# Hybrid transformer block: state-space scan, windowed attention, output projection, feed-forward layer

A Trainium2 kernel in Tile, and a series of changes to it. Each change is traced through the code, then its result is given.

The kernel normalises the input, projects it, runs a chunked state-space scan as matmuls over 32 groups, and computes windowed attention over eight query blocks with two key-value heads. Most large matmuls split each float32 operand into a high and a low part and sum three products in PSUM (`mm3`). All large SBUF tiles come from one pool with `bufs=1`, so each tag is a single slot that passes from tile to tile, while eight PSUM banks are handed out by rotating helpers such as `abank` and `mbank` or named directly. Dependencies between engines are tracked per tile and bank; `pe.pin(True)` additionally fixes the order of the tensor-engine instructions, and `tc.issue_after` places others behind a chosen instruction. `proj` adds both branches, scaled by `g1`, onto the residual tiles `x`.

## The inputs

The reference program's inputs, by name, type and shape:

~~~text
x: float32 [1, 1024, 1024]
c: float32 [1, 1024]
w_mod: float32 [1, 1024, 6144]
b_mod: float32 [1, 6144]
norm1_w: float32 [1, 1024]
w_in: float32 [1, 1024, 1280]
lam_re: float32 [1, 32, 64]
lam_im: float32 [1, 32, 64]
log_dt: float32 [1, 32]
ssm_b_re: float32 [1, 32, 64, 16]
ssm_b_im: float32 [1, 32, 64, 16]
ssm_c_re: float32 [1, 32, 16, 64]
ssm_c_im: float32 [1, 32, 16, 64]
ssm_d: float32 [1, 512]
w_glu: float32 [1, 512, 512]
b_glu: float32 [1, 512]
q_norm_w: float32 [1, 64]
k_norm_w: float32 [1, 64]
rel_bias: float32 [32, 8]
sinks: float32 [1, 8]
out_norm_ssm: float32 [1, 512]
out_norm_attn: float32 [1, 512]
w_out: float32 [1, 1024, 1024]
norm2_w: float32 [1, 1024]
w_up: float32 [1, 1024, 5632]
conv_w: float32 [1, 3, 5632]
conv_b: float32 [1, 5632]
w_down: float32 [1, 2816, 1024]
~~~

## The kernel

This version passes the check below. Parts that the changes do not touch are left out, as marked.

~~~python
import itertools
import math
from contextlib import ExitStack, contextmanager
import concourse.bass as bass
import concourse.tile as tile
from concourse import mybir
from concourse._compat import with_exitstack
F32 = mybir.dt.float32
F32R = mybir.dt.float32r
I32 = mybir.dt.int32
AF = mybir.ActivationFunctionType
ALU = mybir.AluOpType
ADD, SUB, MUL, MAX, MIN = ALU.add, ALU.subtract, ALU.mult, ALU.max, ALU.min
L = 1024
D = 1024
NG, NP, NH = 32, 64, 16
T = 8
NC_ = L // T
DH = 64
FFT = 22
VW = 383
SMALL = {}
_off = 0
for _n, _w in (
    ("lam_re", 32), ("lam_im", 32), ("log_dt", 32), ("sgn", 1), ("nsgn", 1), ("neg", 1), ("eps", 1), ("sink", 8),
    ("b_mod", 48), ("n1w", 8), ("n2w", 8), ("b_glu", 4), ("conv_w", 132), ("conv_b", 44),
    ("ons", 4), ("ona", 4), ("qw", 1), ("kw", 1), ("dskip", 8), ("eye16", 16), ("mod16", 16),
):
    SMALL[_n] = (_off, _w)
    _off += _w
NSMALL = _off
PICK = {
    "EI": "a", "EK": "a", "EP": "avavavavavavavavavavavavavvaav", "ET": "a", "EU": "avaaavaa", "EV": "a", "EW": "a",
    "EZ": "av", "NS0": "a", "NS1": "aav", "PM": "pppvppppp", "QH": "a", "ZH": "v", "YB": "67566556",
}
MOD_AT = (12, 14, 15, 13, 10, 12, 14, 12, 14, 10, 13, 15, 15, 15, 15, 12)
def pick(name, i):
    return PICK[name][i % len(PICK[name])]
LN2 = math.log(2.0)
LN2_HI = 0.693359375
LN2_LO = LN2 - LN2_HI
MAGIC = 12582912.0
TP1 = 6.28125
# ... lines 44 to 47 left out
PI_LO = 3.1415925
@with_exitstack
def hymba_kernel(ctx, tc, xT, c, wmod, wu, wkvq, small, consts, relb, pq, wglu, wout, wup, wdn, out):
    nc = tc.nc
    pool = ctx.enter_context(tc.tile_pool(name="sb", bufs=1))
    pp = ctx.enter_context(tc.tile_pool(name="ps", bufs=1, space=bass.MemoryType.PSUM))
    dp = ctx.enter_context(tc.tile_pool(name="dr", bufs=1, space=bass.MemoryType.DRAM))
    bank = [pp.tile([128, 512], F32, name=f"bk{i}") for i in range(8)]
    SIZES = {"HA": 2048, "HB": 2048, "S16": 4128, "XQ": 4096}
    def new(tag, dt=F32):
        return pool.tile([128, SIZES.get(tag, 1024)], dt, tag=tag, name="t" + tag)
    class RT:
        def __init__(self, ap):
            self.r = ap
            self.f = ap.bitcast(F32)
        def __getitem__(self, key):
            return RT(self.r[key])
    def newr(tag):
        return RT(new(tag, F32R))
    vec, act, pol, sync = nc.vector, nc.scalar, nc.gpsimd, nc.sync
    class PE:
        def __init__(self):
            self.pinned, self.last = False, None
        def issue(self, f, a, k):
            if not self.pinned:
                return f(*a, **k)
            with (tc.issue_after(self.last) if self.last is not None else ExitStack()):
                i = f(*a, **k)
            self.last = i.ins
            return i
        def matmul(self, *a, **k):
            return self.issue(nc.tensor.matmul, a, k)
        def transpose(self, *a, **k):
            return self.issue(nc.tensor.transpose, a, k)
        @contextmanager
        def pin(self, on):
            was, self.pinned = self.pinned, on
            yield
            self.pinned = was
    pe = PE()
    def tt(eng, o, a, b, op):
        return eng.tensor_tensor(out=o, in0=a, in1=b, op=op)
    def ts(o, a, s1, op0, s2=None, op1=None):
        if s2 is None:
            vec.tensor_scalar(out=o, in0=a, scalar1=s1, scalar2=None, op0=op0)
        else:
            vec.tensor_scalar(out=o, in0=a, scalar1=s1, scalar2=s2, op0=op0, op1=op1)
    def stt(o, a, s, b, op0, op1):
        return vec.scalar_tensor_tensor(out=o, in0=a, scalar=s, in1=b, op0=op0, op1=op1)
    ENG = {"v": vec, "p": pol, "a": act}
    def cpy(e, o, i):
        if e == "a":
            act.copy(o, i)
        else:
            ENG[e].tensor_copy(out=o, in_=i)
    def split(x, src, hi_eng="a", lo_eng="v"):
        hi, lo = x
        cpy(hi_eng, hi.r, src)
        tt(ENG[lo_eng], lo.r, src, hi.f, SUB)
    def mm3(o, a, b, start, stop, chain=False):
        pe.matmul(o, a[0].r, b[0].r, start=start, stop=False, skip_group_check=chain)
        pe.matmul(o, a[0].r, b[1].r, start=False, stop=False, skip_group_check=chain)
        pe.matmul(o, a[1].r, b[0].r, start=False, stop=stop, skip_group_check=chain)
    def sl(x, cols):
        return x[0][:, cols], x[1][:, cols]
    def gh(ap):
        return ap.rearrange("p (g h) -> p g h", h=16)
    def half(t):
        return t[:, 0:512], t[:, 512:1024]
    sm = pool.tile([128, NSMALL], F32, name="sm")
    sync.dma_start(out=sm, in_=small)
    def S(name, j=0, n=None):
        o, w = SMALL[name]
        return sm[:, o + j:o + (w if n is None else j + n)]
    cn = pool.tile([128, 384], F32, name="cn")
    ident, ones, bdiag = cn[:, 0:128], cn[:, 128:256], cn[:, 256:384]
    early = new("S16")
    cact = new("X7")
    sync.dma_start(out=cact, in_=c.partition_broadcast(128))
    act.activation(out=cact, in_=cact, func=AF.Silu)
    cad = dp.tile([1024], F32, name="cad")
    sync.dma_start(out=cad, in_=cact[0:1, :])
    mod = pool.tile([128, 48], F32, name="mod")
    mods = pool.tile([128, 16], F32, name="mods")
    def emit_mod(j, st, ca):
        sync.dma_start(out=st, in_=wmod[j])
        vec.tensor_tensor_reduce(
            out=st, in0=st, in1=ca, scale=1.0, scalar=S("b_mod", j, 1), op0=MUL, op1=ADD,
            accum_out=mod[:, j:j + 1],
        )
    eps = S("eps")
    def rsqrt_mean(o, t_, ps, n):
        act.activation(out=o, in_=ps, func=AF.Abs_reciprocal_sqrt, scale=1.0 / n, bias=eps)
        act.activation(out=t_, in_=o, func=AF.Square, scale=math.sqrt(0.5 / n))
        stt(t_, ps, n * 1e-6, t_, ADD, MUL)
        stt(o, t_, -1.5, o, ADD, MUL)
    ab, na = [0], [3]
    def abank():
        ab[0] = (ab[0] + 1) % na[0]
        return bank[4 + ab[0]]
    sb_ = [0]
    def sbank():
        sb_[0] = (sb_[0] + 1) % 3
        return bank[5 + sb_[0]]
    mb = [0]
    def mbank():
        mb[0] = (mb[0] + 1) % 4
        return bank[mb[0]]
    evc = {}
    def evac(o, i, key):
        evc[key] = evc.get(key, -1) + 1
        cpy(pick("E" + key, evc[key]), o, i)
    def xtiles():
        xq = new("XQ")
        return [xq[:, k * 1024:(k + 1) * 1024] for k in range(4)] + [new(f"X{k}") for k in range(4, 8)]
    Bu = pool.tile([128, 32], F32, name="Bu")
    n1s = pool.tile([128, 8], F32, name="n1s")
    ts(n1s, S("n1w"), -1.0, MUL)
    hT, wus = [], []
    for k in range(8):
        if k < 2:
            t_ = newr(("HA", "HB")[k])
            hT.append((t_[:, 0:1024], t_[:, 1024:2048]))
        else:
            hT.append((newr(f"H{2 * k}"), newr(f"H{2 * k + 1}")))
    wux = newr("XQ")
    jt = new("A12")[:, 0:512]
    xs = [new("X4"), new("X5"), new("X6"), early[:, 3072:4096]]
    wst = None
    for k in range(8):
        xk = xs[k % 4]
        sync.dma_start(out=xk, in_=xT[k])
        emit_mod(8 + k, early[:, (k % 3) * 1024:(k % 3 + 1) * 1024], cact)
        if k % 2 == 0:
            wst = new(("W0", "A10")[k // 2 % 2])
            sync.dma_start(out=wst, in_=wu[k // 2])
        w = half(newr(f"U{k}") if k < 4 else wux[:, (k - 4) * 1024:(k - 3) * 1024])
        wus.append(w)
        split(w, wst[:, (k % 2) * 512:(k % 2) * 512 + 512])
        stt(mods[:, k:k + 1], mod[:, 8 + k:9 + k], 1.0, n1s[:, k:k + 1], ADD, MUL)
        hi, lo = hT[k]
        act.activation(out=hi.r, in_=xk, func=AF.Identity, scale=mods[:, k:k + 1])
        stt(lo.r, xk, mods[:, k:k + 1], hi.f, MUL, SUB)
        sq = new(("A11", "A1")[k % 2])
        act.activation(out=sq, in_=xk, func=AF.Square)
        if k == 0:
            sync.dma_start(out=cn, in_=consts[:, 0:384])
        for h in range(2):
            pe.matmul(bank[6 + h], ones, sq[:, h * 512:h * 512 + 512], start=(k == 0), stop=(k == 7))
        if k == 1:
            Q12, P12, Bs_t = new("W1"), new("U5"), new("U4")
            sync.dma_start(out=Q12, in_=pq[0])
            sync.dma_start(out=P12, in_=pq[1])
        for j in range(6):
            mm3(bank[j], sl(hT[k], slice(j, 1024, T)), w, k == 0, k == 7)
    rstd = new("X6")
    rc = pool.tile([128, 8], F32, name="rc")
    rtmp = new("A11")
    for h in range(2):
        hs = slice(h * 512, h * 512 + 512)
        rsqrt_mean(rstd[:, hs], rtmp[:, hs], bank[6 + h], D)
    for j in range(T):
        pe.matmul(bank[7][:, j:j + 1], rstd[0:1, j:1024:T], ones[0:1, 0:1], start=True, stop=True)
    act.copy(rc, bank[7][:, 0:8])
    U = new("S16")[:, 0:4096]
    Uv = U.rearrange("p (g d h) -> p g d h", d=8, h=16)
    def u_out(j, b):
        if pick("EU", j) == "a":
            act.activation(out=Uv[:, :, 7 - j, :], in_=gh(b), func=AF.Identity, scale=rc[:, j:j + 1])
        else:
            ts(Uv[:, :, 7 - j, :], gh(b), rc[:, j:j + 1], MUL)
    for j in range(6):
        u_out(j, bank[j])
    for j, b in ((6, bank[6]), (7, bank[0])):
        for k in range(8):
            mm3(b, sl(hT[k], slice(j, 1024, T)), wus[k], k == 0, k == 7)
        u_out(j, b)
    mst = [new("X4"), new("X5"), new("A9")]
    for k in range(8):
        emit_mod(k, mst[k % 3], cact)
    shs = pool.tile([128, 16], F32R, name="shs")
    shr = RT(shs.rearrange("p (k s) -> p k s", s=2))
    act.copy(shr.r[:, :, 0], mod[:, 0:8])
    tt(vec, shr.r[:, :, 1], mod[:, 0:8], shr.f[:, :, 0], SUB)
    def shift_u():
        b = mbank()
        for k in range(8):
            s_ = [shs[:, 2 * k + i:2 * k + i + 1].to_broadcast([128, 128]) for i in range(2)]
            pe.matmul(b, s_[0], wus[k][0].r, start=(k == 0), stop=False)
            pe.matmul(b, s_[0], wus[k][1].r, start=False, stop=False)
            pe.matmul(b, s_[1], wus[k][0].r, start=False, stop=(k == 7))
        tmp = new("A11")[:, 0:512]
        tt(vec, gh(tmp), gh(b), S("mod16").rearrange("p (o h) -> p o h", o=1).to_broadcast([128, 32, 16]), MUL)
        vec.tensor_reduce(out=Bu, in_=gh(tmp), axis=mybir.AxisListType.X, op=ADD)
    Q1, Q2 = Q12[:, 0:512], Q12[:, 512:1024]
    P1, P2 = P12[:, 0:512], P12[:, 512:1024]
    Bbt = pool.tile([128, 528], F32, name="Bbt")
    vec.memset(Bbt[:, 512:528], 0.0)
    Bb, Bsw, s5 = Bbt[:, 0:512], Bs_t[:, 0:512], Bs_t[:, 512:1024]
    V = [s5[:, i * 32:(i + 1) * 32] for i in range(12)]
    pwt = s5[:, 384:512]
    PWr = pool.tile([128, 288], F32, name="PWr").rearrange("p (g d) -> p g d", d=9)
    PWi = pool.tile([128, 288], F32, name="PWi").rearrange("p (g d) -> p g d", d=9)
    def dexp(o, x_, n_, r, p):
        ts(n_, x_, 1.0 / LN2, MUL, MAGIC, ADD)
        ts(n_, n_, -MAGIC, ADD)
        stt(r, n_, -LN2_HI, x_, MUL, ADD)
        stt(r, n_, -LN2_LO, r, MUL, ADD)
        ts(p, r, 1.0 / 5040.0, MUL)
        for q in (720.0, 120.0, 24.0, 6.0, 2.0, 1.0):
            stt(p, p, 1.0 / q, r, ADD, MUL)
        ts(n_, n_, 127.0, MIN, -127.0, MAX)
        ts(n_, n_, 127.0, ADD, 8388608.0, MUL)
        vec.tensor_copy(out=r.bitcast(I32), in_=n_)
        stt(o, p, 1.0, r, ADD, MUL)
    lr, dt, mag, th, sn, cs = V[0:6]
    ts(lr, S("lam_re"), -1e-4, MIN)
# ... lines 265 to 269 left out
    def trig(o, quarter):
        n_, r = V[6], V[7]
        if quarter:
            ts(n_, th, 1.0 / (2 * math.pi), MUL, 0.25, ADD)
            ts(n_, n_, MAGIC, ADD)
        else:
            ts(n_, th, 1.0 / (2 * math.pi), MUL, MAGIC, ADD)
# ... lines 277 to 306 left out
    tt(vec, fi, fi, den, MUL)
    def cpow(dst, n, src, by):
        o = pwt[:, 0:32 * n].rearrange("p (g d) -> p g d", d=n)
        xr, xi = PWr[:, :, src:src + n], PWi[:, :, src:src + n]
        yr = PWr[:, :, by:by + 1].to_broadcast([128, 32, n])
        yi = PWi[:, :, by:by + 1].to_broadcast([128, 32, n])
        dr, di = PWr[:, :, dst:dst + n], PWi[:, :, dst:dst + n]
        tt(vec, dr, xr, yr, MUL)
        tt(vec, o, xi, yi, MUL)
        tt(vec, dr, dr, o, SUB)
        tt(vec, di, xr, yi, MUL)
        tt(vec, o, xi, yr, MUL)
        tt(vec, di, di, o, ADD)
# ... lines 320 to 322 left out
    def bg(v):
        return v.rearrange("p (g o) -> p g o", o=1).to_broadcast([128, 32, 16])
    f2, t2 = V[0], V[1]
    ts(t0, fi, S("nsgn"), MUL)
    ts(f2, fr, S("nsgn"), MUL)
    ts(t2, fi, -1.0, MUL)
    tt(vec, gh(Bb), gh(Q1), bg(fr), MUL)
    tt(vec, gh(jt), gh(Q2), bg(t0), MUL)
    tt(vec, Bb, Bb, jt, ADD)
    tt(vec, gh(Bsw), gh(Q2), bg(f2), MUL)
    tt(vec, gh(jt), gh(Q1), bg(t2), MUL)
    tt(vec, Bsw, Bsw, jt, ADD)
    act.activation(out=P1, in_=P1, func=AF.Identity, scale=S("sgn"))
    act.activation(out=P2, in_=P2, func=AF.Identity, scale=S("neg"))
    def outer(eng, o, tmp, g0, ng, nd, u, v):
        o = o.rearrange("p (g d h) -> p g d h", d=nd, h=16)
        tmp = tmp.rearrange("p (g d h) -> p g d h", d=nd, h=16)
        shp = [128, ng, nd, 16]
        def bx(w_):
            return gh(w_)[:, g0:g0 + ng, :].rearrange("p g (o h) -> p g o h", o=1).to_broadcast(shp)
        def by(w_):
            return w_[:, g0:g0 + ng, 0:nd].rearrange("p g (d o) -> p g d o", o=1).to_broadcast(shp)
        tt(eng, o, bx(u), by(PWr), MUL)
        tt(eng, tmp, bx(v), by(PWi), MUL)
        tt(eng, o, o, tmp, ADD)
    IB = [new(f"A{5 + i}") for i in range(4)]
    hp = ctx.enter_context(ExitStack())
    hp.enter_context(tc.high_priority(0))
    for i in range(4):
        tmp = new("A10") if i == 3 else IB[i + 1]
        outer(vec, IB[i], tmp, 8 * i, 8, 8, Bb, Bsw)
    hp.close()
    CAt = [new(f"A{i}") for i in range(5)]
    for i in range(4):
        outer(vec, CAt[i][:, 0:1008], CAt[i + 1][:, 0:1008], 7 * i, 7, 9, P1, P2)
    for q in range(2):
        outer(vec, CAt[4][:, q * 288:(q + 1) * 288], CAt[4][:, 600:888], 28 + 2 * q, 2, 9, P1, P2)
    def CA(g):
        return CAt[g // 7][:, (g % 7) * 144:(g % 7 + 1) * 144]
    sA, sB = new("X4"), new("X5")
    scr = [(sA[:, 0:512], sB[:, 0:512]), (sA[:, 512:1024], sB[:, 512:1024])]
    kq = pool.tile([128, 1], F32, name="kq")
    stt(kq, S("qw"), 0.125, S("kw"), MUL, MUL)
    kk = newr("XQ")
    KH, KL = [kk[:, 0:1024], kk[:, 1024:2048]], [kk[:, 2048:3072], kk[:, 3072:4096]]
    vtok = new("A11")
    qx = new("X7")
    qn = []
    bcol = pool.tile([128, 6], F32, name="bcol")
    brow = pool.tile([2, 128 * 2], F32, name="brow")
    def head_w(t):
        wst = new("W0")
        sync.dma_start(out=wst, in_=wkvq[t])
        w = (newr(f"U{2 * (t % 2)}"), newr(f"U{2 * (t % 2) + 1}"))
        split(w, wst)
        if t >= 2:
            qn.append(new(("W1", "U4", "U5")[t - 2]) if t < 5 else qx)
        b, b2, r = abank(), abank(), brow[:, (t % 2) * 128:(t % 2 + 1) * 128]
        for k in range(8):
# ... lines 382 to 384 left out
        vec.tensor_copy(out=r, in_=b[0:2, 0:128])
        with pe.pin(False):
            pe.matmul(b2[:, 0:1], r, ones[0:2, 0:1], start=True, stop=True)
        vec.tensor_copy(out=bcol[:, t:t + 1], in_=b2[:, 0:1])
        return w
    def head_mm(b, w, k, hs):
        mm3(b, sl(w, slice(k * 128, k * 128 + 128)), sl(hT[k], hs), k == 0, k == 7)
    def head_out(t, h, b):
        hs = slice(h * 512, h * 512 + 512)
        dst = (qx if t < 2 else qn[t - 2])[:, hs]
        bc = bcol[:, t:t + 1]
        tt(vec, dst, b, rstd[:, hs], MUL)
# ... lines 397 to 409 left out
        if t == 0:
            ts(dst, dst, kq, MUL)
            for kv in range(2):
                p0, p1 = slice(kv * 64, kv * 64 + 64), slice(64 - kv * 64, 128 - kv * 64)
                kh, kl = KH[kv][:, hs], KL[kv][:, hs]
                act.copy(kh.r[p0, :], dst[p0, :])
                act.copy(kh.r[p1, :], dst[p0, :])
                tt(vec, kl.r[p0, :], dst[p0, :], kh.f[p0, :], SUB)
                vec.tensor_copy(out=kl.r[p1, :], in_=kl.f[p0, :])
    halves = [slice(0, 512), slice(512, 1024)]
    def head(t):
        w = head_w(t)
        yield
        for h in range(2):
            b = mbank()
            for k in range(8):
                head_mm(b, w, k, halves[h])
                if k == 7:
                    with pe.pin(False):
                        head_out(t, h, b)
                yield
    pst = ExitStack()
    pst.enter_context(pe.pin(True))
    shift_u()
    h0 = itertools.chain(*[head(t) for t in range(4)])
    next(h0)
    WJt = [new(f"A{9 + i}") for i in range(4)]
    def emit_wj(i):
        b = abank()
        for q in range(4):
            g = 4 * i + q
            pe.transpose(b[:, q * 128:(q + 1) * 128], IB[g // 8][:, (g % 8) * 128:(g % 8 + 1) * 128], ident)
        evac(WJt[i // 2][:, (i % 2) * 512:(i % 2 + 1) * 512], b, "W")
    UTt = [None] * 4
    def emit_ut(i):
        if i % 2 == 0:
            UTt[i // 2] = new(f"A{5 + i // 2}")
        b = abank()
        for q in range(4):
            g = 4 * i + q
            pe.transpose(b[:, q * 128:(q + 1) * 128], U[:, g * 128:(g + 1) * 128], ident)
        v4 = [a_.rearrange("p (g c) -> p g c", g=4) for a_ in (UTt[i // 2][:, (i % 2) * 512:(i % 2 + 1) * 512], b)]
        tt(vec, v4[0], v4[1], Bu[:, 4 * i:4 * i + 4].rearrange("p (g o) -> p g o", o=1).to_broadcast([128, 4, 128]), ADD)
    for i0, n_ in ((0, 4), (4, 2), (6, 2)):
        for i in range(i0, i0 + n_):
            emit_wj(i)
        for i in range(i0, i0 + n_):
            emit_ut(i)
    def UT(g):
        return UTt[g // 8][:, (g % 8) * 128:(g % 8 + 1) * 128]
    def WJ(g):
        return WJt[g // 8][:, (g % 8) * 128:(g % 8 + 1) * 128]
    scan = new("S16")
    SR = scan[:, 0:2064].rearrange("p (g c) -> p g c", c=129)
    SI = scan[:, 2064:4128].rearrange("p (g c) -> p g c", c=129)
    for i in range(4):
        br_, bi_ = abank(), abank()
        for q in range(4):
            for par in range(2):
                g = 2 * (4 * i + q) + par
                ps = slice(par * 64, par * 64 + 64)
                pe.matmul(br_[ps, q * 128:(q + 1) * 128], WJ(g)[:, 0:64], UT(g), start=True, stop=True)
                pe.matmul(bi_[ps, q * 128:(q + 1) * 128], WJ(g)[:, 64:128], UT(g), start=True, stop=True)
        next(h0)
        evac(SR[:, 4 * i:4 * i + 4, 1:129], br_.rearrange("p (g c) -> p g c", c=128), "I")
        if i != 1:
            next(h0)
        evac(SI[:, 4 * i:4 * i + 4, 1:129], bi_.rearrange("p (g c) -> p g c", c=128), "I")
    vec.memset(SR[:, :, 0:1], 0.0)
    vec.memset(SI[:, :, 0:1], 0.0)
    pst.close()
    em, mid = new("A9"), new("A10")
    rb = em[0:32, 128:136]
    mask = em[:, 256:384]
    vd = dp.tile([8, 128 * VW], F32, name="vd")
    vdv = vd.rearrange("h (p v) -> p h v", v=VW)
    sync.dma_start(out=em[0:32, 0:128], in_=consts[0:32, 384:512])
    sync.dma_start(out=rb, in_=relb)
    pol.memset(mask, -1e30)
    kd = dp.tile([16, 32, 240], F32, name="kd")
    kz = em[0:16, 512:624]
    pol.memset(kz, 0.0)
    sync.dma_start(out=kd[:, :, 0:112], in_=kz.rearrange("p (o x) -> p o x", o=1).to_broadcast([16, 32, 112]))
    rbk = [abank(), abank()]
    for h in range(8):
        pe.matmul(rbk[h // 4][:, (h % 4) * 128:(h % 4 + 1) * 128], rb[:, h:h + 1].to_broadcast([32, 128]),
                  em[0:32, 0:128], start=True, stop=True)
    for j in range(2):
        act.copy(mid[:, j * 512:(j + 1) * 512], rbk[j])
    mk = mask.rearrange("p (o v) -> p o v", o=1)
    sync.dma_start(out=vdv[:, :, 0:128], in_=mk.to_broadcast([128, 8, 128]))
    sync.dma_start(out=vdv[:, :, 256:VW], in_=mk[:, :, 0:127].to_broadcast([128, 8, 127]))
    sync.dma_start(out=vdv[:, :, 128:256], in_=mid.rearrange("p (h v) -> p h v", h=8))
    ka = new("A12")
    kav = ka.rearrange("p (i d h) -> p i d h", d=8, h=16)
    for i2 in range(2):
        b = abank()
        for i1 in range(4):
            for q in range(4):
                g = 8 * q + 4 * i2 + i1
                pe.matmul(b[32 * q:32 * q + 32, i1 * 128:(i1 + 1) * 128], Bbt[:, g * 16:g * 16 + 32], CA(g)[:, 0:128],
                          start=True, stop=True, tile_position=(0, 32 * q))
        evac(ka[:, i2 * 512:(i2 + 1) * 512], b, "K")
    ddv = pool.tile([128, 128], F32, name="ddt").rearrange("p (i h) -> p i h", h=16)
    tt(vec, ddv, S("dskip").rearrange("p (i o) -> p i o", o=1).to_broadcast([128, 8, 16]),
       S("eye16").rearrange("p (o h) -> p o h", o=1).to_broadcast([128, 8, 16]), MUL)
    tt(vec, kav[:, :, 0, :], kav[:, :, 0, :], ddv, ADD)
    for q in range(4):
# ... lines 518 to 534 left out
    ep = pool.tile([128, 14 * 16], F32, name="ep")
# ... lines 536 to 542 left out
    for l in range(1, 6):
# ... lines 544 to 547 left out
        tt(vec, ei[l], et, et, ADD)
    def cmac(l, dst, src, n):
        step = max(1, 512 // n)
        for g0 in range(0, 16, step):
# ... lines 552 to 569 left out
    QS = {}
# ... lines 571 to 585 left out
    def WI(g):
        return WIt[g // 16][:, (g % 16) * 128:(g % 16 + 1) * 128]
# ... lines 588 to 627 left out
    for k in range(4):
        if k % 2 == 0:
            wst = new("W0")
            sync.dma_start(out=wst, in_=wglu[k // 2])
        wg.append(half(wgt[k // 2][:, (k % 2) * 1024:(k % 2 + 1) * 1024]))
        split(wg[k], wst[:, (k % 2) * 512:(k % 2) * 512 + 512])
    mx = {}
    bw = pool.tile([128, 8], F32, name="bw")
    ts(bw[:, 0:4], S("ons"), -0.5, MUL)
    ts(bw[:, 4:8], S("ona"), -1.0, MUL)
    rss = new("W1")[:, 0:512]
    sgt = [new("U4"), new("U5")]
    bg2 = pool.tile([128, 4], F32, name="bg2")
    ts(bg2, S("b_glu"), 0.5, MUL)
    for h in range(2):
        hs = slice(h * 512, h * 512 + 512)
        for n in range(4):
            b = sbank()
            for k in range(4):
                mm3(b, sl(wg[k], slice(n * 128, n * 128 + 128)), zs[k, h], k == 0, k == 3)
            sg = sgt[n // 2][:, (n % 2) * 512:(n % 2) * 512 + 512]
            act.activation(out=sg, in_=b, func=AF.Tanh, scale=0.5, bias=bg2[:, n:n + 1])
            stt(zT[n][:, hs], sg, 1.0, zT[n][:, hs], ADD, MUL)
        acc, sq = half(new("A8"))
        for n in range(4):
            src = zT[n][:, hs]
            act.activation(out=(sq if n else acc), in_=src, func=AF.Square)
            if n:
                tt(vec, acc, acc, sq, ADD)
        b = sbank()
        pe.matmul(b, ones, acc, start=True, stop=True)
        rsqrt_mean(rss, sq, b, 2048)
        for n in range(4):
            src = zT[n][:, hs]
            stt(src, src, bw[:, n:n + 1], rss, MUL, MUL)
            mx[n, h] = half(newr(f"A{n + 4 * h}"))
            split(mx[n, h], src)
    def branch_norm(h):
        src = [yT[h][i // 2][:, i % 2, :] for i in range(4)]
        tg_ = (("U4", "U5"), ("H4", "H5"))[h]
        (acc, sq), (rs, yt) = half(new(tg_[0])), half(new(tg_[1]))
        act.activation(out=acc, in_=src[0], func=AF.Square)
        for m in range(1, 4):
            act.activation(out=sq, in_=src[m], func=AF.Square)
            tt(vec, acc, acc, sq, ADD)
        b = bank[(7, 0)[h]]
        pe.matmul(b, ones, acc, start=True, stop=True)
        rsqrt_mean(rs, yt, b, 512)
        for m in range(4):
            yo = (yt, sq)[m % 2]
            stt(yo, src[m], bw[:, 4 + m:5 + m], rs, MUL, MUL)
            mx[4 + m, h] = half(newr(f"H{8 + 4 * h + m}"))
            split(mx[4 + m, h], yo)
    hp = ctx.enter_context(ExitStack())
    hp.enter_context(tc.high_priority(0))
    yT = [[new(f"U{2 * h + j}").rearrange("p (i t) -> p i t", i=2) for j in range(2)] for h in range(2)]
    att = pool.tile([128, 16 * 20], F32, name="att")
    for n in range(8):
        av = bank[2]
        for kv in range(2):
            u = 2 * n + kv
            w_ = 256 if n else 128
            k0 = (n - 1) * 128 if n else 0
            P = new(("H4", "H5", "A12")[u % 3])[:, 0:4 * w_].rearrange("p (i j) -> p i j", i=4)
            PT = new(("H6", "H7")[u % 2])
            m_, ng, su, es, rd = [att[:, 20 * u + 4 * z:20 * u + 4 * z + 4] for z in range(5)]
            for i2 in range(2):
                b = bank[i2]
                for i1 in range(2):
                    o = b[:, i1 * 256:i1 * 256 + w_]
                    lq = QS[2 * i2 + i1, kv, n // 4].r[:, (n % 4) * 128:(n % 4) * 128 + 128]
                    pe.matmul(o, lq, KH[kv].r[:, k0:k0 + w_], start=True, stop=False)
                    pe.matmul(o, lq, KL[kv].r[:, k0:k0 + w_], start=False, stop=True)
                for i1 in range(2):
                    i = 2 * i2 + i1
                    vec.tensor_tensor_reduce(
                        out=P[:, i, :], in0=b[:, i1 * 256:i1 * 256 + w_], in1=Tb[kv][:, i, 256 - w_:256],
                        scale=1.0, scalar=S("sink", 4 * kv + i, 1), op0=ADD, op1=MAX, accum_out=m_[:, i:i + 1],
                    )
            ts(ng, m_, -1.0, MUL)
            tt(vec, es, S("sink", 4 * kv, 4), m_, SUB)
            with tc.issue_after(gelus[7]):
                act.activation(out=es, in_=es, func=AF.Exp)
                for i in range(4):
                    act.activation(out=P[:, i, :], in_=P[:, i, :], func=AF.Exp, bias=ng[:, i:i + 1],
                                   accum_out=su[:, i:i + 1])
            tt(vec, rd, su, es, ADD)
            unit.append(vec.reciprocal(out=rd, in_=rd).ins)
            tt(ENG[pick("PM", u)], P, P, rd.rearrange("p (i o) -> p i o", o=1).to_broadcast([128, 4, w_]), MUL)
            nb = w_ // 128
            for kb in range(nb):
                b = bank[3 + kb]
                for i in range(4):
                    pe.transpose(b[:, i * 128:(i + 1) * 128], P[:, i, kb * 128:kb * 128 + 128], ident)
                evac(PT[:, kb * 512:kb * 512 + 512], b, "P")
            for kb in range(nb):
                blk = (n - 1 + kb) if n else 0
                pe.matmul(av[kv * 64:kv * 64 + 64, :], vtok[:, blk * 128 + kv * 64:blk * 128 + kv * 64 + 64],
                          PT[:, kb * 512:kb * 512 + 512], start=(kb == 0), stop=(kb == nb - 1))
        for j in range(2):
            evac(yT[n // 4][j][:, :, (n % 4) * 128:(n % 4) * 128 + 128],
                 av[:, 256 * j:256 * j + 256].rearrange("p (i q) -> p i q", i=2), "T")
        if n % 4 == 3:
            branch_norm(n // 4)
    hp.close()
    xq = new("XQ")
    x = [xq[:, k * 1024:(k + 1) * 1024] for k in range(4)] + [new(f"X{k}") for k in range(4, 8)]
    for k in range(8):
        sync.dma_start(out=x[k], in_=xT[k])
    ld = [0]
    slots = [("U0", "U1"), ("U4", "U5"), ("U0", "U1")]
    slots += [(("U4", "U5"), ("U2", "U3"), ("U0", "U1"))[i % 3] for i in range(5)]
    def wload(src):
        i = ld[0]
        ld[0] += 1
        st = new("W0" if i < 4 else f"W{i % 2}")
        sync.dma_start(out=(st if len(src.shape) == 2 else st.rearrange("p (d c) -> p d c", d=2)), in_=src)
        w = (newr(slots[i][0]), newr(slots[i][1]))
        split(w, st)
        return w
    n2s = pool.tile([128, 8], F32, name="n2s")
    ts(n2s, S("n2w"), -1.0, MUL)
    wo2 = wout.rearrange("d p (b c) -> b p d c", b=2)
    def proj(d, h, br_i, b, w):
        for k in range(4):
            mm3(b, sl(w, slice((d % 2) * 512 + k * 128, (d % 2) * 512 + k * 128 + 128)), mx[4 * br_i + k, h], k == 0, k == 3)
        hs = slice(h * 512, h * 512 + 512)
        g1 = mod[:, 16 + d:17 + d]
        return stt(x[d][:, hs], b, g1, x[d][:, hs], MUL, ADD)
    ma = new("S16")
    cact3 = ma[:, 0:1024]
    sync.dma_start(out=cact3, in_=cad.partition_broadcast(128))
    mst = [ma[:, 1024 * i:1024 * i + 1024] for i in (1, 2, 3)]
    order = (4, 5, 6, 7, 0, 1, 2, 3)
    wS = {}
    for i, d in enumerate(order):
        if i % 2 == 0:
            st = new("W0")
            sync.dma_start(out=st.rearrange("p (d c) -> p d c", d=2), in_=wo2[0, :, d:d + 2])
            t_ = newr(("HA", "HB")[(i // 2 + 1) % 2])
            w = (t_[:, 0:1024], t_[:, 1024:2048])
            split(w, st)
        wS[d] = w
        for h in range(2 if d > 3 else 1):
            proj(d, h, 0, bank[5 + h], w)
        for q in (2 * i, 2 * i + 1):
            with tc.issue_after(unit[MOD_AT[q]]):
                emit_mod(24 + q, mst[q % 3], cact3)
    for k in range(8):
        stt(mods[:, 8 + k:9 + k], mod[:, 32 + k:33 + k], 1.0, n2s[:, k:k + 1], ADD, MUL)
    ht, A = {}, {}
    def spots(*tags):
        out_ = []
        for tag in tags:
            t_ = newr(tag)
            out_ += [half(t_[:, i:i + 1024]) for i in range(0, min(4096, SIZES.get(tag, 1024)), 1024)]
        return out_
    def normed(k, h, rs):
        t_ = ht[k, h]
        stt(t_, x[k][:, h * 512:h * 512 + 512], mods[:, 8 + k:9 + k], rs, MUL, MUL)
        act.activation(out=t_, in_=t_, func=AF.Identity, bias=mod[:, 24 + k:25 + k])
    def operand(i, k, v):
        split(A[i][k], v, "a", "v")
    wraw, wp, ri, wi_ = {}, {}, [0], [0]
    raws = ["W0", "W1", "W0", "W1"]
    ptags = ["U2", "U3"] + ["U0", "U1", "U4", "U5", "U2", "U3", 0, 1, 2, 3]
    wq = []
    def raw(f, which):
        i = ri[0]
        ri[0] += 1
        t_ = new(raws[i] if i < LEADS else (("X4", "W0"), ("X5", "W1"))[which][f % 2])
        sync.dma_start(out=t_, in_=wup[f + FFT * which])
        wraw[f, which] = half(t_)
# ... lines 801 to 823 left out
    M = {}
    CHAIN = {6: 1, 7: 1, 4: 1, 3: 5}
    def product(f, i):
        M[f, i] = M[f, CHAIN[i]] if i in CHAIN else free.pop(0)
        b = bank[M[f, i]]
        for k in range(4):
            mm3(b, sl(wp[f, i], slice(k * 128, k * 128 + 128)), A[i][k], k == 0 and i not in CHAIN, k == 3, i in CHAIN)
    xd = [dp.tile([128, 1024], F32, name=f"xd{d}") for d in range(8)]
    gd = [dp.tile([128, 1024], F32, name=f"gd{f}") for f in range(FFT)]
# ... lines 833 to 849 left out
    def rms(h):
        acc, sq = accs[h]
        pe.matmul(bank[4], ones, acc, start=True, stop=True)
        rsqrt_mean(sq, acc, bank[4], D)
        tags = ("H4", "H5", "H6", "H7") if h else ("A0", "A1", "A2", "A3")
        for k, t_ in enumerate([q for tag in tags for q in half(new(tag))]):
            ht[k, h] = t_
        return sq
# ... lines 858 to 936 left out
    cw = S("conv_w")
    def conv(t_, tl, src):
        act.activation(out=t_, in_=src, func=AF.Identity, scale=cw[:, 88 + tl:89 + tl], bias=S("conv_b", tl, 1))
        for lag in (1, 2):
            o = 44 * (2 - lag) + tl
            stt(t_[:, lag:1024], src[:, 0:1024 - lag], cw[:, o:o + 1], t_[:, lag:1024], MUL, ADD)
# ... lines 943 to 947 left out
    DEST = {1: (0, 0), 2: (0, 0), 3: (1, 0), 6: (1, 0), 5: (1, 1), 7: (1, 1), 4: (0, 1)}
    G, W = {}, {}
    def fetch(p):
        ts_ = [t_[:, i:i + 1024] for tag in homes[p] for t_ in (new(tag),) for i in range(0, min(4096, SIZES.get(tag, 1024)), 1024)]
        for j in range(2):
            sync.dma_start(out=ts_[j], in_=gd[2 * p + j])
            sync.dma_start(out=ts_[2 + j], in_=wdn[2 * p + j])
            for h in range(2):
                G[p, h, j] = ts_[j][:, h * 512:h * 512 + 512]
                W[p, j, h] = ts_[2 + j][:, h * 512:h * 512 + 512]
    def mixed(v):
        r_ = half(newr(SLOTS[cn_["slot"] % len(SLOTS)]))
        cn_["slot"] += 1
        split(r_, v, "a", "vvp"[cn_["split"] % 3])
        cn_["split"] += 1
        return r_
    SLOTS = ("U0", "U1", "U4", "U5", "U2", "U3", "A8", "H7", "H6")
# ... lines 965 to 986 left out
    def mix_next():
        if len(ready) < len(steps):
            c_, i, p = steps[len(ready)]
            ready.append(operands(i, p))
# ... lines 991 to 1009 left out
    AHEAD = 7
# ... lines 1011 to 1043 left out
    XL = {21: (0, 1, 2, 3), 30: (4, 5, 6, 7)}
    XP = {24: 0, 25: 1, 26: 2, 27: 3, 33: 4, 34: 5, 35: 6, 36: 7}
    xt, pend, touched, banks = {}, None, set(), {}
    np_ = 0
    AH = 3
# ... lines 1049 to 1082 left out
def _layout(inp):
# ... lines 1084 to 1087 left out
    def kt(w, cols):
        return w[:, cols].reshape(8, 128, len(cols)).transpose(1, 0, 2).reshape(128, 8 * len(cols))
# ... lines 1090 to 1096 left out
    def cols(v, n):
        return v.reshape(n, 128).T
    sm = np.zeros((128, NSMALL), f)
    def put(name, a):
        o, w = SMALL[name]
        sm[:a.shape[0], o:o + w] = a
# ... lines 1103 to 1125 left out
    put("mod16", np.tile(np.eye(16, dtype=f), (8, 1)))
    put("eye16", np.tile(np.eye(32, 16, dtype=f), (4, 1)))
# ... lines 1128 to 1158 left out
def kernel(**inputs):
# ... lines 1160 to 1166 left out
    for i, a in enumerate(_layout(inputs)):
        arrays[f"in_{i}_dram"] = a
        args.append(nc.dram_tensor(f"in_{i}_dram", a.shape, _mybir.dt.from_np(a.dtype), kind="ExternalInput").ap())
    args.append(nc.dram_tensor("out_0_dram", (8, 128, 1024), _mybir.dt.float32, kind="ExternalOutput").ap())
# ... lines 1171 to 1175 left out
~~~

## The check

Each version is built for the chip and then run in the instruction-level simulator with its race detector on. The run must end, and the outputs must be finite and agree with the reference within bounds. A version can fail by a data race (a PSUM bank conflict among them), a semaphore race, a deadlock, NaN or inf, wrong values, a read of memory that it has not written, or a refusal by the build. The simulator fills memory that was never written with NaN and refuses most reads of bytes that still belong to an earlier tile. Tile gives a tile its slot at its first write; tiles of one tag take their slots in the order in which the code first writes them, while other ready work may be reordered; a deadlock over slots is found when the kernel is built.

## Change 1, to the kernel above

This one passes the check and is taken as given; some later changes start from it.

~~~diff
--- before.py
+++ after.py
@@ -732,8 +732,6 @@
     hp.close()
     xq = new("XQ")
     x = [xq[:, k * 1024:(k + 1) * 1024] for k in range(4)] + [new(f"X{k}") for k in range(4, 8)]
-    for k in range(8):
-        sync.dma_start(out=x[k], in_=xT[k])
     ld = [0]
     slots = [("U0", "U1"), ("U4", "U5"), ("U0", "U1")]
     slots += [(("U4", "U5"), ("U2", "U3"), ("U0", "U1"))[i % 3] for i in range(5)]
@@ -753,6 +751,10 @@
             mm3(b, sl(w, slice((d % 2) * 512 + k * 128, (d % 2) * 512 + k * 128 + 128)), mx[4 * br_i + k, h], k == 0, k == 3)
         hs = slice(h * 512, h * 512 + 512)
         g1 = mod[:, 16 + d:17 + d]
+        if br_i == 0:
+            i = act.activation(out=x[d][:, hs], in_=b, func=AF.Identity, scale=g1)
+            pol.dma_start(out=x[d][:, hs], in_=xT[d][:, hs], accum_op=ADD)
+            return i
         return stt(x[d][:, hs], b, g1, x[d][:, hs], MUL, ADD)
     ma = new("S16")
     cact3 = ma[:, 0:1024]
~~~

## Change 2, on top of change 1

~~~diff
--- before.py
+++ after.py
@@ -30,8 +30,8 @@
     _off += _w
 NSMALL = _off
 PICK = {
-    "EI": "a", "EK": "a", "EP": "avavavavavavavavavavavavavvaav", "ET": "a", "EU": "avaaavaa", "EV": "a", "EW": "a",
-    "EZ": "av", "NS0": "a", "NS1": "aav", "PM": "pppvppppp", "QH": "a", "ZH": "v", "YB": "67566556",
+    "EI": "a", "EK": "a", "EP": "aaaaaaaav", "EU": "avaaavaa", "EV": "a", "EW": "a",
+    "EZ": "a", "NS0": "a", "NS1": "aav", "QH": "a", "ZH": "a", "YB": "67566556",
 }
 MOD_AT = (12, 14, 15, 13, 10, 12, 14, 12, 14, 10, 13, 15, 15, 15, 15, 12)
 def pick(name, i):
@@ -448,8 +448,9 @@
         for q in range(4):
             g = 4 * i + q
             pe.transpose(b[:, q * 128:(q + 1) * 128], U[:, g * 128:(g + 1) * 128], ident)
-        v4 = [a_.rearrange("p (g c) -> p g c", g=4) for a_ in (UTt[i // 2][:, (i % 2) * 512:(i % 2 + 1) * 512], b)]
-        tt(vec, v4[0], v4[1], Bu[:, 4 * i:4 * i + 4].rearrange("p (g o) -> p g o", o=1).to_broadcast([128, 4, 128]), ADD)
+        for q in range(4):
+            g = 4 * i + q
+            act.activation(out=UTt[i // 2][:, (g % 8) * 128:(g % 8 + 1) * 128], in_=b[:, q * 128:(q + 1) * 128], func=AF.Identity, bias=Bu[:, g:g + 1])
     for i0, n_ in ((0, 4), (4, 2), (6, 2)):
         for i in range(i0, i0 + n_):
             emit_wj(i)
@@ -663,24 +664,20 @@
             mx[n, h] = half(newr(f"A{n + 4 * h}"))
             split(mx[n, h], src)
     def branch_norm(h):
-        src = [yT[h][i // 2][:, i % 2, :] for i in range(4)]
-        tg_ = (("U4", "U5"), ("H4", "H5"))[h]
-        (acc, sq), (rs, yt) = half(new(tg_[0])), half(new(tg_[1]))
-        act.activation(out=acc, in_=src[0], func=AF.Square)
-        for m in range(1, 4):
-            act.activation(out=sq, in_=src[m], func=AF.Square)
-            tt(vec, acc, acc, sq, ADD)
-        b = bank[(7, 0)[h]]
-        pe.matmul(b, ones, acc, start=True, stop=True)
-        rsqrt_mean(rs, yt, b, 512)
+        ssq, rs, tm = [att[:, 128 * h + 4 * z:128 * h + 4 * z + 4] for z in range(3)]
+        rsqrt_mean(rs, tm, ssq, 512)
+        for j in range(4):
+            act.activation(out=Y[h][j], in_=Y[h][j], func=AF.Identity, scale=rs[:, j:j + 1])
         for m in range(4):
-            yo = (yt, sq)[m % 2]
-            stt(yo, src[m], bw[:, 4 + m:5 + m], rs, MUL, MUL)
-            mx[4 + m, h] = half(newr(f"H{8 + 4 * h + m}"))
-            split(mx[4 + m, h], yo)
+            b = bank[m if h else 7]
+            for j in range(4):
+                pe.transpose(b[:, j * 128:(j + 1) * 128], Y[h][j][:, m * 128:(m + 1) * 128], ident)
+            hi, lo = mx[4 + m, h] = half(newr(f"H{8 + 4 * h + m}"))
+            act.activation(out=hi.r, in_=b, func=AF.Identity, scale=bw[:, 4 + m:5 + m])
+            stt(lo.r, b, bw[:, 4 + m:5 + m], hi.f, MUL, SUB)
     hp = ctx.enter_context(ExitStack())
     hp.enter_context(tc.high_priority(0))
-    yT = [[new(f"U{2 * h + j}").rearrange("p (i t) -> p i t", i=2) for j in range(2)] for h in range(2)]
+    Y = [[y for j in range(2) for y in half(new(f"U{2 * h + j}"))] for h in range(2)]
     att = pool.tile([128, 16 * 20], F32, name="att")
     for n in range(8):
         av = bank[2]
@@ -688,9 +685,11 @@
             u = 2 * n + kv
             w_ = 256 if n else 128
             k0 = (n - 1) * 128 if n else 0
-            P = new(("H4", "H5", "A12")[u % 3])[:, 0:4 * w_].rearrange("p (i j) -> p i j", i=4)
+            Pt = new(("H4", "H5", "A12")[u % 3])
+            P = Pt[:, 0:4 * w_].rearrange("p (i j) -> p i j", i=4)
             PT = new(("H6", "H7")[u % 2])
-            m_, ng, su, es, rd = [att[:, 20 * u + 4 * z:20 * u + 4 * z + 4] for z in range(5)]
+            m_, ng, su, es = [att[:, 16 * u + 4 * z:16 * u + 4 * z + 4] for z in range(4)]
+            rd = att[:, 256 + 8 * n + kv:264 + 8 * n:2]
             for i2 in range(2):
                 b = bank[i2]
                 for i1 in range(2):
@@ -713,20 +712,21 @@
                                    accum_out=su[:, i:i + 1])
             tt(vec, rd, su, es, ADD)
             unit.append(vec.reciprocal(out=rd, in_=rd).ins)
-            tt(ENG[pick("PM", u)], P, P, rd.rearrange("p (i o) -> p i o", o=1).to_broadcast([128, 4, w_]), MUL)
             nb = w_ // 128
             for kb in range(nb):
                 b = bank[3 + kb]
                 for i in range(4):
                     pe.transpose(b[:, i * 128:(i + 1) * 128], P[:, i, kb * 128:kb * 128 + 128], ident)
                 evac(PT[:, kb * 512:kb * 512 + 512], b, "P")
-            for kb in range(nb):
-                blk = (n - 1 + kb) if n else 0
-                pe.matmul(av[kv * 64:kv * 64 + 64, :], vtok[:, blk * 128 + kv * 64:blk * 128 + kv * 64 + 64],
-                          PT[:, kb * 512:kb * 512 + 512], start=(kb == 0), stop=(kb == nb - 1))
-        for j in range(2):
-            evac(yT[n // 4][j][:, :, (n % 4) * 128:(n % 4) * 128 + 128],
-                 av[:, 256 * j:256 * j + 256].rearrange("p (i q) -> p i q", i=2), "T")
+            for i in range(4):
+                for kb in range(nb):
+                    blk = (n - 1 + kb) if n else 0
+                    pe.matmul(av[:, (2 * i + kv) * 64:(2 * i + kv) * 64 + 64], PT[:, kb * 512 + i * 128:kb * 512 + i * 128 + 128],
+                              vtok[:, blk * 128 + kv * 64:blk * 128 + kv * 64 + 64], start=(kb == 0), stop=(kb == nb - 1))
+        y = Y[n // 4][n % 4]
+        g8 = [a_.rearrange("p (g d) -> p g d", g=8) for a_ in (y, av)]
+        tt(vec, g8[0], g8[1], att[:, 256 + 8 * n:264 + 8 * n].rearrange("p (g o) -> p g o", o=1).to_broadcast([128, 8, 64]), MUL)
+        act.activation(out=Pt[:, 0:512], in_=y, func=AF.Square, accum_out=att[:, 128 * (n // 4) + n % 4:128 * (n // 4) + n % 4 + 1])
         if n % 4 == 3:
             branch_norm(n // 4)
     hp.close()
~~~

The change moves attention's normalisation behind the value matmul, keeps the output token-major in `Y`, transposes it in `branch_norm`, and shifts several evacuations between engines. Two things are to be checked: whether the columns of `att` that `ssq`, `rs` and `tm` reuse hold no value still needed, and whether the head order in `av`, `rd` and `Y` gives `mx` the rows that its weights expect.

`att` has 320 columns. Unit `u` keeps `m_`, `ng`, `su` and `es` at `16 * u` to `16 * u + 15`, which ends at 255, and `rd` takes 256 to 319. `ssq`, `rs` and `tm` are columns 0 to 11 or 128 to 139, the `m_`, `ng` and `su` of units 0 and 8. Those are read by the steps that form `ng` and `es`, the Exp activations and the add into `rd`, inside `n = 0` and `n = 4` and before that block's Square accumulates. Tracked dependencies keep this order, so no live value is lost.

The matmuls of `i`, `kv` fill `av` from column `(2 * i + kv) * 64`, and the step of 2 puts their `rd` at `256 + 8 * n + 2 * i + kv`. Each group is closed before the next start; the Trainium skill's PSUM page says a start clears written-bits, not data.

Columns `m * 128` onward of `Y` are `i = m`, `kv` 0 then 1. Transposed, they lie at partition `kv * 64 + d`, with block `j` at columns `j * 128`, exactly the rows `yT` gave `mx[4 + m, h]`.

Verdict: it passes the check.

Result: the version passed the check.

## Change 3, on top of change 1

~~~diff
--- before.py
+++ after.py
@@ -30,8 +30,8 @@
     _off += _w
 NSMALL = _off
 PICK = {
-    "EI": "a", "EK": "a", "EP": "avavavavavavavavavavavavavvaav", "ET": "a", "EU": "avaaavaa", "EV": "a", "EW": "a",
-    "EZ": "av", "NS0": "a", "NS1": "aav", "PM": "pppvppppp", "QH": "a", "ZH": "v", "YB": "67566556",
+    "EI": "a", "EK": "a", "EP": "aaaaaaaav", "ET": "a", "EU": "avaaavaa", "EV": "a", "EW": "a",
+    "EZ": "a", "NS0": "a", "NS1": "aav", "PM": "pppvppppp", "QH": "a", "ZH": "a", "YB": "67566556",
 }
 MOD_AT = (12, 14, 15, 13, 10, 12, 14, 12, 14, 10, 13, 15, 15, 15, 15, 12)
 def pick(name, i):
@@ -140,7 +140,7 @@
         act.activation(out=o, in_=ps, func=AF.Abs_reciprocal_sqrt, scale=1.0 / n, bias=eps)
         act.activation(out=t_, in_=o, func=AF.Square, scale=math.sqrt(0.5 / n))
         stt(t_, ps, n * 1e-6, t_, ADD, MUL)
-        stt(o, t_, -1.5, o, ADD, MUL)
+        return stt(o, t_, -1.5, o, ADD, MUL)
     ab, na = [0], [3]
     def abank():
         ab[0] = (ab[0] + 1) % na[0]
@@ -205,7 +205,7 @@
     rtmp = new("A11")
     for h in range(2):
         hs = slice(h * 512, h * 512 + 512)
-        rsqrt_mean(rstd[:, hs], rtmp[:, hs], bank[6 + h], D)
+        normed1 = rsqrt_mean(rstd[:, hs], rtmp[:, hs], bank[6 + h], D).ins
     for j in range(T):
         pe.matmul(bank[7][:, j:j + 1], rstd[0:1, j:1024:T], ones[0:1, 0:1], start=True, stop=True)
     act.copy(rc, bank[7][:, 0:8])
@@ -222,9 +222,10 @@
         for k in range(8):
             mm3(b, sl(hT[k], slice(j, 1024, T)), wus[k], k == 0, k == 7)
         u_out(j, b)
-    mst = [new("X4"), new("X5"), new("A9")]
-    for k in range(8):
-        emit_mod(k, mst[k % 3], cact)
+    mst = [new("X4"), new("X5"), new("A0")]
+    with tc.issue_after(normed1):
+        for k in range(8):
+            emit_mod(k, mst[k % 3], cact)
     shs = pool.tile([128, 16], F32R, name="shs")
     shr = RT(shs.rearrange("p (k s) -> p k s", s=2))
     act.copy(shr.r[:, :, 0], mod[:, 0:8])
@@ -236,7 +237,7 @@
             pe.matmul(b, s_[0], wus[k][0].r, start=(k == 0), stop=False)
             pe.matmul(b, s_[0], wus[k][1].r, start=False, stop=False)
             pe.matmul(b, s_[1], wus[k][0].r, start=False, stop=(k == 7))
-        tmp = new("A11")[:, 0:512]
+        tmp = new("A1")[:, 0:512]
         tt(vec, gh(tmp), gh(b), S("mod16").rearrange("p (o h) -> p o h", o=1).to_broadcast([128, 32, 16]), MUL)
         vec.tensor_reduce(out=Bu, in_=gh(tmp), axis=mybir.AxisListType.X, op=ADD)
     Q1, Q2 = Q12[:, 0:512], Q12[:, 512:1024]
@@ -344,21 +345,15 @@
             return w_[:, g0:g0 + ng, 0:nd].rearrange("p g (d o) -> p g d o", o=1).to_broadcast(shp)
         tt(eng, o, bx(u), by(PWr), MUL)
         tt(eng, tmp, bx(v), by(PWi), MUL)
-        tt(eng, o, o, tmp, ADD)
+        return tt(eng, o, o, tmp, ADD).ins
     IB = [new(f"A{5 + i}") for i in range(4)]
     hp = ctx.enter_context(ExitStack())
     hp.enter_context(tc.high_priority(0))
     for i in range(4):
         tmp = new("A10") if i == 3 else IB[i + 1]
-        outer(vec, IB[i], tmp, 8 * i, 8, 8, Bb, Bsw)
+        with tc.issue_after(normed1):
+            built = outer(vec, IB[i], tmp, 8 * i, 8, 8, Bb, Bsw)
     hp.close()
-    CAt = [new(f"A{i}") for i in range(5)]
-    for i in range(4):
-        outer(vec, CAt[i][:, 0:1008], CAt[i + 1][:, 0:1008], 7 * i, 7, 9, P1, P2)
-    for q in range(2):
-        outer(vec, CAt[4][:, q * 288:(q + 1) * 288], CAt[4][:, 600:888], 28 + 2 * q, 2, 9, P1, P2)
-    def CA(g):
-        return CAt[g // 7][:, (g % 7) * 144:(g % 7 + 1) * 144]
     sA, sB = new("X4"), new("X5")
     scr = [(sA[:, 0:512], sB[:, 0:512]), (sA[:, 512:1024], sB[:, 512:1024])]
     kq = pool.tile([128, 1], F32, name="kq")
@@ -448,13 +443,15 @@
         for q in range(4):
             g = 4 * i + q
             pe.transpose(b[:, q * 128:(q + 1) * 128], U[:, g * 128:(g + 1) * 128], ident)
-        v4 = [a_.rearrange("p (g c) -> p g c", g=4) for a_ in (UTt[i // 2][:, (i % 2) * 512:(i % 2 + 1) * 512], b)]
-        tt(vec, v4[0], v4[1], Bu[:, 4 * i:4 * i + 4].rearrange("p (g o) -> p g o", o=1).to_broadcast([128, 4, 128]), ADD)
-    for i0, n_ in ((0, 4), (4, 2), (6, 2)):
-        for i in range(i0, i0 + n_):
-            emit_wj(i)
-        for i in range(i0, i0 + n_):
-            emit_ut(i)
+        for q in range(4):
+            g = 4 * i + q
+            act.activation(out=UTt[i // 2][:, (g % 8) * 128:(g % 8 + 1) * 128], in_=b[:, q * 128:(q + 1) * 128], func=AF.Identity, bias=Bu[:, g:g + 1])
+    for i in range(8):
+        emit_ut(i)
+        if i == 3:
+            next(h0)
+    for i in range(8):
+        emit_wj(i)
     def UT(g):
         return UTt[g // 8][:, (g % 8) * 128:(g % 8 + 1) * 128]
     def WJ(g):
@@ -470,7 +467,8 @@
                 ps = slice(par * 64, par * 64 + 64)
                 pe.matmul(br_[ps, q * 128:(q + 1) * 128], WJ(g)[:, 0:64], UT(g), start=True, stop=True)
                 pe.matmul(bi_[ps, q * 128:(q + 1) * 128], WJ(g)[:, 64:128], UT(g), start=True, stop=True)
-        next(h0)
+        if i:
+            next(h0)
         evac(SR[:, 4 * i:4 * i + 4, 1:129], br_.rearrange("p (g c) -> p g c", c=128), "I")
         if i != 1:
             next(h0)
@@ -478,6 +476,16 @@
     vec.memset(SR[:, :, 0:1], 0.0)
     vec.memset(SI[:, :, 0:1], 0.0)
     pst.close()
+    CAt = [new(f"A{i}") for i in range(5)]
+    later = ExitStack()
+    later.enter_context(tc.issue_after(built))
+    for i in range(4):
+        outer(vec, CAt[i][:, 0:1008], CAt[i + 1][:, 0:1008], 7 * i, 7, 9, P1, P2)
+    for q in range(2):
+        outer(vec, CAt[4][:, q * 288:(q + 1) * 288], CAt[4][:, 600:888], 28 + 2 * q, 2, 9, P1, P2)
+    later.close()
+    def CA(g):
+        return CAt[g // 7][:, (g % 7) * 144:(g % 7 + 1) * 144]
     em, mid = new("A9"), new("A10")
     rb = em[0:32, 128:136]
     mask = em[:, 256:384]
~~~

The change emits all `emit_ut` calls before `emit_wj`, adds `Bu` on the scalar engine, builds `CAt` after the scan inputs, and moves two scratch tiles. Two things are to be checked: whether `UTt` can take tags A5 to A8 from `IB` under the pinned PE order and the `abank` rotation, and whether `P12` still holds `P1` and `P2` when `CAt` is built.

`IB[0]` to `IB[3]` hold tags A5 to A8, one slot each under `bufs=1`. `emit_wj(0)` and `emit_wj(1)` read `IB[0]`; calls 2 and 3 read `IB[1]`. `UTt[0]` and `UTt[1]` ask for A5 and A6 at their first writes, the activations of `emit_ut(0)` and `emit_ut(2)`. Under `pe.pin(True)` each pinned PE instruction is queued behind the pinned one traced before it, so `emit_wj(0)` stands behind all eight `emit_ut` calls.

`abank()` rotates over three banks, from `ab, na = [0], [3]`. The transposes of `emit_ut(0)`, `emit_ut(1)` and `emit_ut(2)` fill them, and their activations wait for A5, A5 and A6. `emit_ut(3)` draws the bank of `emit_ut(0)` and must wait until that activation has read it. PE stops there, `emit_wj(0)` never issues, `IB[0]` keeps A5, and the activation of `emit_ut(0)` never gets its slot.

`P12` is on U5. `h0` chains heads 0 to 3, and `qn` asks for U5 only at `t` equal to 4, so this place holds. The circle over A5 stops the build.

Verdict: it deadlocks.

Result: the version deadlocked.

~~~text
DeadlockException: Deadlock detected!
Tile tA5_643 (needed by I-648, InstActivation from kernel.py::448) is waiting for a slot of tag 'A5' of pool 'sb' (bufs=1); all of that tag's slots are held by tA5_561.
Tile tS16_754 (needed by I-845, InstMemset from kernel.py::476) is waiting for a slot of tag 'S16' of pool 'sb' (bufs=1); all of that tag's slots are held by tS16_382.
Tile tA6_660 (needed by I-665, InstActivation from kernel.py::448) is waiting for a slot of tag 'A6' of pool 'sb' (bufs=1); all of that tag's slots are held by tA6_562.
Tile tW0_1176 (needed by I-1177, InstDMACopy from kernel.py::370) is waiting for a slot of tag 'W0' of pool 'sb' (bufs=1); all of that tag's slots are held by tW0_1086.
[cut]
~~~

## Change 4, on top of change 2

~~~diff
--- before.py
+++ after.py
@@ -751,10 +751,6 @@
             mm3(b, sl(w, slice((d % 2) * 512 + k * 128, (d % 2) * 512 + k * 128 + 128)), mx[4 * br_i + k, h], k == 0, k == 3)
         hs = slice(h * 512, h * 512 + 512)
         g1 = mod[:, 16 + d:17 + d]
-        if br_i == 0:
-            i = act.activation(out=x[d][:, hs], in_=b, func=AF.Identity, scale=g1)
-            pol.dma_start(out=x[d][:, hs], in_=xT[d][:, hs], accum_op=ADD)
-            return i
         return stt(x[d][:, hs], b, g1, x[d][:, hs], MUL, ADD)
     ma = new("S16")
     cact3 = ma[:, 0:1024]
~~~

The change deletes the branch-0 path of `proj`, its activation and its accumulating DMA from `xT`, so that both branches go through the `stt`. Two things are to be checked: whether each branch's contribution enters `x[d][:, hs]` exactly once, and whether `x[d][:, hs]` has been filled from `xT` before the first `stt` reads it.

After the deletion each call of `proj` runs four `mm3`, twelve matmuls, into `b`, with start only at `k == 0` and stop only at `k == 3`. One `stt` then multiplies `b` by `g1` and adds it to the half. `g1` is column `16 + d` of `mod` for either value of `br_i`, so a call contributes its branch exactly once. This place holds.

In the version it starts from, `x = [...]` is followed directly by `ld = [0]`, with no load between. There the activation wrote each half, and `pol.dma_start(out=x[d][:, hs], in_=xT[d][:, hs], accum_op=ADD)` brought in `xT`; both are now gone. `order` begins with 4, and every line from the creation of `x` to `proj(4, 0, 0, bank[5], w)` is printed, with writes to W0, S16, HB and small tiles only.

The first instruction on `x[4]` is thus the `stt`, which reads the half as its last operand and gives the tile its X4 slot only by its own output. It reads bytes of an earlier X4 tile in place of `xT`.

Verdict: it reads memory that it has not written, or goes out of bounds.

Result: the version read memory that it had not written, or went out of bounds.

~~~text
RuntimeError: Attempt to read data for sbuf tensor tX4_2744 (id: 218) accessed memory that's potentially conflicting with
  - tX4_1770 (line 58, id: 136)
~~~

## Change 5, to the kernel above

~~~diff
--- before.py
+++ after.py
@@ -448,8 +448,9 @@
         for q in range(4):
             g = 4 * i + q
             pe.transpose(b[:, q * 128:(q + 1) * 128], U[:, g * 128:(g + 1) * 128], ident)
-        v4 = [a_.rearrange("p (g c) -> p g c", g=4) for a_ in (UTt[i // 2][:, (i % 2) * 512:(i % 2 + 1) * 512], b)]
-        tt(vec, v4[0], v4[1], Bu[:, 4 * i:4 * i + 4].rearrange("p (g o) -> p g o", o=1).to_broadcast([128, 4, 128]), ADD)
+        for q in range(4):
+            g = 4 * i + q
+            act.activation(out=UTt[i // 2][:, (g % 8) * 128:(g % 8 + 1) * 128], in_=b[:, q * 128:(q + 1) * 128], func=AF.Identity, bias=Bu[:, g:g + 1])
     for i0, n_ in ((0, 4), (4, 2), (6, 2)):
         for i in range(i0, i0 + n_):
             emit_wj(i)
@@ -732,8 +733,6 @@
     hp.close()
     xq = new("XQ")
     x = [xq[:, k * 1024:(k + 1) * 1024] for k in range(4)] + [new(f"X{k}") for k in range(4, 8)]
-    for k in range(8):
-        sync.dma_start(out=x[k], in_=xT[k])
     ld = [0]
     slots = [("U0", "U1"), ("U4", "U5"), ("U0", "U1")]
     slots += [(("U4", "U5"), ("U2", "U3"), ("U0", "U1"))[i % 3] for i in range(5)]
~~~

The change adds `Bu` in `emit_ut` with one scalar-engine activation per group in place of one vector add, and removes the loop that loads `x` from `xT`. Two things are to be checked: whether each activation pairs column `g` of `Bu` with group `g` of `UTt` and of the bank, and whether `x[d][:, hs]` holds `xT` when `proj` reads it.

In `emit_ut`, `g` is `4 * i + q`, and the transpose of group `g` fills bank columns from `q * 128`. The activation reads those columns, takes `Bu[:, g:g + 1]` as bias and writes from `(g % 8) * 128` of `UTt[i // 2]`. Since `i // 2` equals `g // 8` and `(i % 2) * 512 + q * 128` equals `(g % 8) * 128`, this is where `UT(g)` reads. The Trainium skill's ScalarE page gives the bias as a per-partition operand added before the function, so Identity yields the same sum. This place holds.

`x[4]` is created by `new("X4")`, and the lines from there to the first `proj` call in the `order` loop are printed in full. With the load loop removed, they fill W0, `cact3`, `n2s` and the split weights. `order` begins with 4, so `proj(4, 0, 0, bank[5], w)` runs its `stt` on `x[4]` first.

That `stt` reads the half as its last operand, while the tile's first write, which assigns the slot, is the output of the same instruction. It therefore reads bytes left by an earlier X4 tile; on a chip the residual would be stale data.

Verdict: it reads memory that it has not written, or goes out of bounds.

Result: the version read memory that it had not written, or went out of bounds.

~~~text
RuntimeError: Attempt to read data for sbuf tensor tX4_2658 (id: 222) accessed memory that's potentially conflicting with
  - tX4_1770 (line 58, id: 136)
~~~
